# A change to a kernel

A Trainium2 kernel in raw Bass. Each change is traced through the code before it is run; then its result is given, and at the end why.

## The inputs

From the reference program:

~~~python
D_MODEL = 1024
BATCH = 1
SEQ = 512
DEPTH = 1
SSD_EXPAND = 2
D_INNER = SSD_EXPAND * D_MODEL
SSD_HEAD_DIM = 64
SSD_HEADS = D_INNER // SSD_HEAD_DIM
SSD_GROUPS = 8
SSD_STATE = 128
SSD_CONV = 5
SSD_CHUNK = 128
CONV_DIM = D_INNER + 2 * SSD_GROUPS * SSD_STATE
ATTN_HEAD_DIM = 64
ATTN_Q_HEADS = D_MODEL // ATTN_HEAD_DIM
ATTN_KV_HEADS = 4
ATTN_WIDTH = ATTN_Q_HEADS * ATTN_HEAD_DIM
KV_WIDTH = ATTN_KV_HEADS * ATTN_HEAD_DIM
WINDOW = 128
BLOCK = 128
N_BUCKETS = 32
MAX_DISTANCE = 128
D_FF = 4 * D_MODEL
EPS = 1e-6
IN_SPLITS = (D_INNER, CONV_DIM, 2 * SSD_HEADS, ATTN_WIDTH, KV_WIDTH, KV_WIDTH, 2 * D_MODEL)
N_IN = sum(IN_SPLITS)
N_MEM = 256
MIX_WIDTH = D_MODEL
M_HEADS = 4
M_WIDTH = MIX_WIDTH // 2
M_DV = M_WIDTH // M_HEADS
M_DK = M_DV // 2
CONV_K = 4
CHUNK = 64
F_BIAS_LO = 3.0
F_BIAS_HI = 6.0
A_HEADS = 4
A_DV = 128
A_WIDTH = A_HEADS * A_DV
Q_LORA = 256
KV_LORA = 128
NOPE_DIM = 128
ROPE_DIM = 64
A_QK = NOPE_DIM + ROPE_DIM
ROPE_THETA = 10000.0
X_HEADS = 4
def setup_inputs(seed=0):
    out = dict(first_inputs(seed))
    for name, value in second_inputs(seed + 1).items():
        if name != "x":
            out[name + "_2"] = value
    return out
def setup_inputs(seed=0):
    import zlib
    import numpy as np
    out = dict(_drawn_inputs(seed))
    spreads = {}
    factors = {'d_skip': 2.787,
     'attn_sink': 8.0,
     'norm_mix_g_2': 4.614,
     'conv_b_2': 7.895,
     'b_igate_2': 64.0,
     'm_out_g_2': 8.0,
     'cq_norm_g_2': 8.0,
     'ckv_norm_g_2': 6.325,
     'qk_norm_q_2': 8.0,
     'qk_norm_k_2': 8.0,
     'a_out_g_2': 7.409,
     'norm_x_g_2': 8.0,
     'norm_mem_g_2': 8.0,
     'xq_norm_g_2': 8.0,
     'xk_norm_g_2': 8.0,
     'norm_ffn_g_2': 4.51}
    for name, (base, spread) in spreads.items():
        noise = np.random.default_rng([zlib.crc32(name.encode()), seed]).standard_normal(out[name].shape)
        drawn = base * np.exp(spread * noise) if base else spread * noise
        out[name] = __import__('jax').numpy.asarray(drawn.astype(out[name].dtype))
    for name, factor in factors.items():
        out[name] = (out[name] * factor).astype(out[name].dtype)
    return out
~~~

## The kernel

This version passes the check below. Parts that the changes do not touch are left out, as marked.

~~~python
from contextlib import ExitStack
import numpy as np
import concourse.bass as bass
from concourse import mybir
F32 = mybir.dt.float32
F32R = mybir.dt.float32r
I32 = mybir.dt.int32
ALU = mybir.AluOpType
ACT = mybir.ActivationFunctionType
AX = mybir.AxisListType
P = 128
S = 512
T = S // P
D = 1024
DB = D // P
# ... lines 16 to 30 left out
M_HEADS, M_DV, M_DK = 4, 128, 64
CONV2 = 4
IF0, CQ0, CKV0, KR0, IN2 = 1536, 1544, 1800, 1928, 1992
A_HEADS, NOPE, ROPE, A_DV = 4, 128, 64, 128
A_QK = NOPE + ROPE
# ... lines 36 to 38 left out
def build_program(nc, io, out):
    ctx = ExitStack()
    with ctx:
# ... lines 42 to 53 left out
        with nc.sbuf_tensor("a_free_hi", [P, 16, S], F32) as a_free_hi, nc.sbuf_tensor("a_free_lo", [P, 16, S], F32) as a_free_lo:
# ... lines 55 to 58 left out
        arena = sb("arena", [P, ARENA])
        banks = [ctx.enter_context(nc.psum_tensor(f"bank{i}", [P, 512], F32)) for i in range(8)]
        ident = sb("ident", [P, P])
# ... lines 62 to 76 left out
        def A(off, n):
            return arena[:, off:off + n]
# ... lines 79 to 89 left out
        def colv(name, i=0, n=1, p0=0, p1=P):
            c = col_at[name] + i
            return cols[p0:p1, c:c + n]
# ... lines 93 to 169 left out
        class Linear:
            made = []
            panels = blocks = 0
            def __init__(self, n, kb, w, offs, src):
                self.n, self.kb, self.w, self.offs, self.src = n, kb, w, offs, src
                self.parts = 1
                self.pieces = None
                self.p0, self.b0, self.nb = Linear.panels, Linear.blocks, len(offs)
                Linear.panels += n
                Linear.blocks += n * len(offs)
                Linear.made.append(self)
# ... lines 181 to 183 left out
        w_in2 = rows_of(io["w_in_2"][0])
        def column_panels(w, c0, n, width=256):
            return lambda i: w[:, :, bass.ds(i * width + c0, width)]
# ... lines 187 to 198 left out
        L_ssd = []
        for g in range(GROUPS):
            L_ssd.append((pair(B0 + g * STATE, C0 + g * STATE, STATE),
                          Linear(1, DB, 256, [0, 128], column_panels(w_in, XBC0 + g * 256, 1)),
                          Linear(1, DB, 256, [0, 128], column_panels(w_in, g * 256, 1))))
        L_gate_ssd = Linear(4, DB, 256, [0, 128], column_panels(w_in, GATE0, 4))
        L_ssd_out = tall(io["w_ssd_out"][0], 0, D)
        L_attn, L_gate_attn = [], []
        def gate_panel(b):
            return Linear(1, DB, P, [0], column_panels(w_in, GATE0 + D + b * P, 1, P))
        for g in range(KV_HEADS):
            L_attn.append((Linear(1, DB, 256, [0, 128], column_panels(w_in, Q0 + g * 256, 1)),
                           pair(K0 + g * 64, V0 + g * 64, 64)))
            Linear.blocks += 1
# ... lines 213 to 218 left out
        def mlp_linears(w1, w2):
            w1v = rows_of(w1)
            out = []
            for half in range(2):
                out.append((Linear(8, DB, 256, [0, 128], column_panels(w1v, half * 2048, 8)),
                            tall(w2, half * 16, D)))
            return out
# ... lines 226 to 239 stand in the diff
        L_gate_m.append(Linear(1, DB, 256, [0, 128], column_panels(w_in2, 1280, 1)))
        L_out2 = full(io["w_out_2"][0], D)
        L_kvx = full(io["wkv_x_2"][0], D)
        L_qx = full(io["wq_x_2"][0], 512)
        wo_x = rows_of(io["wo_x_2"][0])
        L_ox = Linear(2, 4, 512, [0, 128, 256, 384], column_panels(wo_x, 0, 2, 512))
# ... lines 246 to 248 left out
        split_ready = sem("split_ready")
        acc_ready = sem("acc_ready")
        acc_free = sem("acc_free")
# ... lines 252 to 262 left out
        def landed_at(panel):
            return 16 * sum(L.parts * len([i for i in range(L.n) if L.p0 + i <= panel and (panel - L.p0 - i) % 2 == 0])
                            for L in Linear.made)
# ... lines 266 to 283 left out
        def pe_panel(pe, L, i, j0, X, koff=0, ntok=S, only=None, ready=None, ks=None):
            xh, xl = X
            idx = L.p0 + i
            slot = (L.p0 + j0) % 2
            ks = ks or range(L.kb)
            if ks[0] == 0:
                pe.wait_ge(split_ready, idx + 1)
            for j, off in enumerate(L.offs):
                if only is not None and j != only:
                    continue
                blk = L.b0 + i * L.nb + j
                bank = banks[(L.b0 + j0 * L.nb + j) % 4]
                if (not isinstance(blk, int) or blk >= 4) and ks[0] == 0:
                    pe.wait_ge(acc_free, blk - 3)
                for k in ks:
                    c = k * L.w + off
                    wh, wl = w_hi[:, slot, c:c + P], w_lo[:, slot, c:c + P]
                    if ready and j == j0 == 0:
                        pe.wait_ge(*ready(k))
                    for n, (a, b) in enumerate(((wh, xh), (wh, xl), (wl, xh))):
                        mm = pe.matmul(bank[:, 0:ntok], a, b[:, koff + k, 0:ntok],
                                       start=(k == 0 and n == 0), stop=(k == L.kb - 1 and n == 2))
                if ks[-1] == L.kb - 1:
                    mm.then_inc(acc_ready, 1)
        def pe_panel_rows(pe, L, i, X, ready, koff=0):
# ... lines 309 to 311 left out
            pe.wait_ge(split_ready, L.p0 + i + 1)
# ... lines 313 to 329 left out
        def pe_panel_tokens(pe, L, i, j0, X, only=None, width=None):
            xh, xl = X
            slot = (L.p0 + j0) % 2
            width = width or L.w
            pe.wait_ge(split_ready, L.p0 + i + 1)
            for j in range(T // 2):
                if only is not None and j != only:
                    continue
                blk = L.b0 + i * L.nb + j
                pe.wait_ge(acc_free, blk - 3)
                for t in range(2):
                    tok = slice((2 * j + t) * P, (2 * j + t + 1) * P)
                    for k in range(L.kb):
                        wh, wl = (w[:, slot, k * width:(k + 1) * width] for w in (w_hi, w_lo))
                        for n, (a, b) in enumerate(((xh, wh), (xl, wh), (xh, wl))):
                            mm = pe.matmul(banks[blk % 4][:, t * width:(t + 1) * width], a[:, k, tok], b,
                                           start=(k == 0 and n == 0), stop=(k == L.kb - 1 and n == 2))
                mm.then_inc(acc_ready, 1)
        def pe_linear(pe, L, X, koff=0, ntok=S, ready=None):
# ... lines 349 to 357 left out
        def acc(L, b, p0=0, p1=P, n=S):
# ... lines 359 to 366 left out
        h_x = (h_hi, h_lo)
        a_x = (a_hi, a_lo)
        a_upper_x = (a_hi[:, 8:16, :], a_lo[:, 8:16, :])
        tp_ready, tp_hi, tp_free = sem("tp_ready"), sem("tp_hi"), sem("tp_free")
        tp_n = {"pe": 0, "act": 0, "dve": 0}
        def pe_to_features(pe, src, tiles, nb, ring=banks[4:8], ready=None, first=0):
            for b in range(first, nb):
# ... lines 374 to 377 left out
                if b >= len(ring):
                    pe.wait_ge(tp_free, n + 1 - len(ring))
# ... lines 380 to 382 left out
        def act_to_features(act, dst, d0, nb, gain, tiles, ring=banks[4:8], first=0):
            for b in range(first, nb):
                n = tp_n["act"]
                tp_n["act"] += 1
                act.wait_ge(tp_ready, n + 1)
                scale = gain(b) if gain else 1.0
                act.activation(dst[0][:, d0 + b, 0:tiles * P], ring[b % len(ring)][:, 0:tiles * P], ACT.Copy,
                               scale=scale).then_inc(tp_hi, 1)
        def dve_to_features(dve, dst, d0, nb, gain, tiles, ring=banks[4:8], first=0):
            for b in range(first, nb):
# ... lines 393 to 402 left out
                ins.then_inc(tp_free, 1)
# ... lines 404 to 417 left out
        def dve_row_stats(dve, n, width, per=1):
# ... lines 419 to 425 left out
            dve.tensor_scalar(var[:, 0:n], src, 1.0 / width, EPS, ALU.mult, ALU.add).then_inc(rs_var, 1)
# ... lines 427 to 471 left out
        def root_act(act):
            nx_n["root"] += 1
            act.wait_ge(nx_sum, nx_n["root"])
            act.activation(nstat, banks[4][:, 0:T], ACT.Sqrt, scale=1.0 / D, bias=eps_col).then_inc(nx_root, 1)
# ... lines 476 to 489 left out
        def unscaled_act(act, gain, ready, dst=h_x, slow=False):
            for b in range(DB):
                act.wait_ge(*ready(b))
                act.activation(dst[0][:, b, :], xT[:, b, :], ACT.Copy, scale=colv(gain, b)).then_inc(nx_hi, 1)
# ... lines 494 to 502 left out
        def unscaled_dve(dve, gain, b, dst=h_x):
            dve.wait_ge(nx_hi, nx_n["hd"] + 1)
            nx_n["hd"] += 1
            dve.scalar_tensor_tensor(dst[1][:, b, :], xT[:, b, :], colv(gain, b), dst[0][:, b, :].bitcast(F32), ALU.mult, ALU.subtract).then_inc(nx_lo, 1)
# ... lines 507 to 532 left out
        def post_dve(dve, post_gain, gain):
            root_dve(dve)
            for b in range(DB + 2):
                if b < DB:
                    dve.scalar_tensor_tensor(YA[:, b, :], YA[:, b, :], colv(post_gain, b), NROW[:], ALU.mult, ALU.mult).then_inc(nx_post, 1)
# ... lines 538 to 554 left out
        def start_scale_act(act):
            act.wait_ge(x_rstd, 1)
            for t in range(2, T):
                act.activation(XIN[:, t, :], XIN[:, t, :], ACT.Copy, scale=rstd[:, t:t + 1]).then_inc(x_scaled, 1)
# ... lines 559 to 585 left out
        def act_evac(act, L, dst):
            for b in range(L.n * L.nb):
                act.wait_ge(acc_ready, L.b0 + b + 1)
                act.activation(dst(b), acc(L, b), ACT.Copy).then_inc(acc_free, 1)
# ... lines 590 to 616 left out
        def dt_stage_act(act):
            act.wait_ge(acc_ready, L_dt.b0 + 1)
            act.activation(dtT[0:64, :], acc(L_dt, 0, 0, 64), ACT.Copy).then_inc(acc_free, 1)
            act.activation(tmps[7][:, 0:64], colv("a_log", 0, 64), ACT.Exp).then_inc(dt_act, 1)
            act.wait_ge(dt_dve, 1)
            act.activation(tmps[2], tmps[1], ACT.Exp).then_inc(dt_act, 1)
# ... lines 623 to 625 left out
            act.activation(OUTD, banks[5][:, 0:256], ACT.Exp).then_inc(dt_act, 1)
            act.activation(STW, banks[5][:, 256:512], ACT.Exp).then_inc(dt_act, 1)
# ... lines 628 to 703 left out
        def conv_center_act(act, g, b):
# ... lines 705 to 707 left out
            act.activation(PB[g % 2][:, b, :], acc(L, j), ACT.Identity, scale=colv(f"conv_w{CONV // 2}", cb),
                           bias=colv("conv_b", cb)).then_inc(conv_raw, 1)
# ... lines 710 to 734 left out
        TOK = ((0, 4), (2, 7), (3, 5))
        def tok_pe(pe, g, which):
            for n in which:
                b, bank = TOK[n]
# ... lines 739 to 746 left out
        def tok_act(act, g, which):
            x_ = XTOK[g % 2]
            dsts = (btok, x_[:, :, 0:128], x_[:, :, 128:256])
            for n in which:
                b, bank = TOK[n]
                act.wait_ge(gt_ready, 3 * g + n + 1)
                act.activation(dsts[n], banks[bank][:].rearrange(t_f, t=T), ACT.Copy).then_inc(gt_done, 1)
# ... lines 754 to 806 left out
        def chunk_out_pe(pe, g, c):
# ... lines 808 to 811 left out
            if c == 0:
                pe.wait_ge(tp_free, tp_n["pe"])
# ... lines 814 to 823 left out
        def chunk_act(act, g, c):
# ... lines 825 to 828 left out
            act.activation(EX, banks[4][:], ACT.Exp).then_inc(df_exp, 1)
# ... lines 830 to 866 left out
        def chunk_out_dve(dve, g, c):
# ... lines 868 to 873 left out
            dve.wait_ge(acc_free, L_ssd[g][2].b0 + 2)
# ... lines 875 to 911 left out
        def gate_act(act, L, b, dst, c0):
            act.wait_ge(acc_ready, L.b0 + b + 1)
            act.activation(dst, acc(L, b), ACT.Sigmoid, bias=colv("b_gate", c0 + b)).then_inc(acc_free, 1)
# ... lines 915 to 920 left out
        def ssd_block_pe(pe, g, b):
            if g < GROUPS:
                L, j = ssd_block(L_ssd[g], b)
                (pe_panel if b < 4 else pe_panel_tokens)(pe, L, 0, 0, h_x, only=j)
            else:
                pe_panel(pe, L_gate_ssd, b // 2, b // 2, h_x, only=b % 2)
        def ssd_stage_pe(pe):
# ... lines 928 to 938 left out
                        pe.wait_ge(st_done, 3 * g + 3)
                        gnorm_pe(pe, g - 1)
                    for b in PE_BLOCKS[c]:
                        ssd_block_pe(pe, g + 1, b)
                    chunk_out_pe(pe, g, c)
            for b in range(6, DB):
# ... lines 945 to 951 stand in the diff
            act.wait_ge(raw_landed[slot], landed_at(L.p0 + i))
            act.wait_ge(acc_ready, last_block(L.p0 + i - 2))
            act.activation(w_hi[:, slot, 0:size], raw[:, slot, 0:size], ACT.Copy).then_inc(high_by_act, 1)
        def ssd_stage_act(act):
            for b in range(4):
                conv_center_act(act, 0, b)
# ... lines 958 to 961 left out
            for g in range(GROUPS):
                conv_act(act, g, 5)
                tok_act(act, g, (0, 1))
                if g + 1 < GROUPS:
                    split_high_act(act, L_ssd[g + 1][1])
                tok_act(act, g, (2,))
                preload(act, ACT.Sqrt if g else ACT.Exp)
                if g:
                    gnorm_act(act, g - 1)
                for c in range(T):
                    chunk_act(act, g, c)
                    if g + 1 < GROUPS and c == 0:
                        split_high_act(act, L_ssd[g + 1][2])
                    if g + 2 < GROUPS and c == 2:
                        split_high_act(act, L_ssd[g + 2][0])
# ... lines 977 to 1028 left out
        def ssd_out_act(act):
# ... lines 1030 to 1032 left out
            for b in range(DB):
                act.wait_ge(mt_ready, b + 1)
                act.activation(MEMT[:, b, :], banks[4 + b % 4][:, 0:N_MEM], ACT.Copy, scale=colv("norm_mem", b)).then_inc(mt_read, 1)
# ... lines 1036 to 1101 left out
        def attn_act(act, units, mem, hooks=None):
            n0 = at_base["act"]
            at_base["act"] += len(units)
            def probs(u):
# ... lines 1106 to 1110 left out
                act.activation(L, L, ACT.Exp, scale=-1.0, bias=stat[:, s:s + 1], accum_out=stat[:, s + 1:s + 2]).then_inc(at_p, 1)
            def copy(u):
# ... lines 1113 to 1117 left out
                act.activation(mem[1][n % 2][:, 0:w["n"]], turn_bank[:, 0:w["n"]], ACT.Copy).then_inc(at_c, 1)
# ... lines 1119 to 1167 left out
        def bias_act(act):
            act.wait_ge(br_ready, 1)
            act.activation(bias_row[0:16, :], banks[7][0:16, :], ACT.Copy, scale=8.0).then_inc(br_done, 1)
# ... lines 1171 to 1212 left out
        def window_pe(pe):
# ... lines 1214 to 1217 left out
            def parts(u, L, b=0):
# ... lines 1219 to 1233 left out
        def window_q_act(act, g, b):
            L = L_attn[g][0]
            act.wait_ge(acc_ready, L.b0 + b + 1)
            for i, rows in enumerate(HALVES):
                act.activation(QS[g % 2][rows, 2 * b + i, :], acc(L, b)[rows], ACT.Copy).then_inc(wq_hi, 1)
# ... lines 1239 to 1246 left out
        def window_kv_act(act, g):
# ... lines 1248 to 1251 left out
            act.activation(VT[64:128, :], acc(L, 0, 64, 128), ACT.Copy).then_inc(wk_hi, 1)
# ... lines 1253 to 1259 left out
        def window_v_act(act, g):
            L = L_attn[g][1]
            act.wait_ge(acc_ready, L.b0 + 2)
            act.activation(VTOK[g % 2], acc(L, 1)[:, 0:256].rearrange("p (t f) -> p t f", t=T), ACT.Copy).then_inc(acc_free, 1)
# ... lines 1264 to 1331 left out
        def mix_act(act):
            for b in range(DB):
                act.wait_ge(mixed, b + 1)
                act.activation(a_hi[:, 8 + b, :], YS[:, b, :], ACT.Copy).then_inc(mix_hi, 1)
# ... lines 1336 to 1339 left out
            for t in range(T):
                act.dma_start(colv("pos", t).bitcast(I32), io["positions_2"][0, t * P:(t + 1) * P].rearrange("(p o) -> p o", o=1)).then_inc(pos_loaded, 16)
            preload(act, ACT.Sqrt)
            for b in range(DB):
                act.wait_ge(acc_ready, L_o.b0 + b + 1)
                act.activation(YA[:, b, :], acc(L_o, b), ACT.Copy).then_inc(acc_free, 1)
# ... lines 1346 to 1348 left out
        def mix_dve(dve):
            def low(b):
# ... lines 1351 to 1385 left out
        def mlp_act(act, k):
            for half in range(2):
                L1, L2 = L_mlp[k][half]
                def high(b):
                    act.wait_ge(acc_free, L1.b0 + b + 1)
                    act.activation(a_hi[:, b, :], SQR[b % 2], ACT.Copy).then_inc(ml_hi, 1)
# ... lines 1392 to 1410 left out
        def mlp_dve(dve, k):
            for half in range(2):
                L1, L2 = L_mlp[k][half]
                n0 = 32 * k + 16 * half
                def low(b):
# ... lines 1416 to 1419 left out
                for b in range(16):
# ... lines 1421 to 1425 left out
                    low(b)
# ... lines 1427 to 1440 left out
        def split_act(act, src, d, n=S):
            sp_n["act"] += 1
            act.activation(a_hi[:, d, 0:n], src, ACT.Copy).then_inc(sp_hi, 1)
        def split_dve(dve, src, d, n=S):
            sp_n["dve"] += 1
            dve.wait_ge(sp_hi, sp_n["dve"])
            dve.tensor_tensor(a_lo[:, d, 0:n], src, a_hi[:, d, 0:n].bitcast(F32), ALU.subtract).then_inc(sp_lo, 1)
        def flat(t, b0, n):
            return t[:, b0:b0 + n, :].rearrange("p b s -> p (b s)")
        QM = A(0, 1024).rearrange("p (b s) -> p b s", b=2)
# ... lines 1451 to 1458 stand in the diff
        OM = A(7444, 2048).rearrange("p (t f) -> p t f", t=T)
        CONV_IN = [a_free_hi[:, b, :] for b in (13, 14, 5, 6)]
        GCOL = small[:, 72:88].rearrange("p (t h) -> p t h", t=T)
        NCOL = small[:, 88:104].rearrange("p (t h) -> p t h", t=T)
        EOFF = (0, 512, 896, 1152)
        EWS = [EW, flat(a_free_hi, 8, 3)]
# ... lines 1465 to 1467 left out
        AQ, BQ = (a_free_hi[:, 11, 256 * i:256 * (i + 1)].rearrange("p (t f) -> p t f", t=T) for i in range(2))
        AK, BK = (w.rearrange("p (t f) -> p t f", t=T) for w in (A(4096, 256), a_free_hi[:, 4, 0:256]))
        CQT = A(7444, 1024).rearrange("p (t f) -> p t f", t=T)
        CKT = A(8468, 768).rearrange("p (t f) -> p t f", t=T)
        KX = a_free_hi[:, 15, 0:256].rearrange("p (t f) -> p t f", t=T)
        KR2 = a_free_hi[:, 12, :].rearrange("p (t f) -> p t f", t=T)
        TURNED = [A(o, 256).rearrange("p (h f) -> p h f", h=A_HEADS) for o in (4096, 9492)]
        QT = [flat(t, 0, 3)[:, 768 * i:768 * (i + 1)] for t in (a_free_hi, a_free_lo) for i in range(2)]
        RT = [A(3072 + 256 * t, 256) for t in range(T)]
        KT = [RING[0], RING[1], a_free_lo[:, 3, :], a_free_hi[:, 15, :]]
        SQUARES = [a_free_hi[:, 3, :], a_free_hi[:, 12, :]]
        K_SQUARES = [a_free_hi[:, b, 256 * i:256 * (i + 1)].rearrange("p (h f) -> p h f", h=2) for b in (3, 12) for i in range(2)]
        VL = flat(a_free_lo, 11, 4).rearrange("p (h t f) -> p h t f", h=A_HEADS, t=T)
        QN, KN = a_free_hi[:, 4:8, :], a_free_lo[:, 4:8, :]
        QR, KR = a_free_hi[:, 13:15, :], a_free_lo[:, 15, :]
        OA = A(0, 2048).rearrange("p (t f) -> p t f", t=T)
        free6 = [t[:, b, :] for t in (a_free_hi, a_free_lo) for b in (8, 9, 10)]
        AMEM = free6[0:4], free6[4:6]
        MEMB = A(2048, 2048)
        ml = {k: sem("ms_" + k) for k in ("gates", "rows", "conv", "uc", "qk", "act", "dve", "pe", "arg", "exp", "w", "num", "out", "bc", "head", "ss", "root")}
        lt = {k: sem("lt_" + k) for k in ("ang", "sin", "table", "ss", "root", "inverse", "low", "kr", "red", "qn", "k", "kn", "turn", "kept")}
# ... lines 1489 to 1513 left out
        def rope_tables_act(act):
            act.wait_ge(lt["ang"], 1)
            k, c = A(2176, 128), A(2304, 128)
            for dst, src, sign in ((SINM, k, -1.0), (SINP, k, 1.0), (COS, c, 1.0)):
                act.activation(dst.rearrange("p t f -> p (t f)"), src, ACT.Sin, scale=sign).then_inc(lt["sin"], 1)
# ... lines 1519 to 1559 left out
        def conv_act2(act, b):
            act.wait_ge(ml["conv"], b + 1)
            act.activation(RING[b % 2], RING[b % 2], ACT.Silu).then_inc(ml["uc"], 1)
            act.wait_ge(ml["uc"], b + 1)
            split_act(act, RING[b % 2], b)
        def gates_in_act(act):
            act.wait_ge(acc_ready, L_if.b0 + 1)
            act.activation(GATE_ROWS, acc(L_if, 0, 0, 2 * M_HEADS), ACT.Copy).then_inc(acc_free, 1)
        def gates_dve(dve):
            r2, e, u, lnu, d1, m, lf = GATE_PARTS
            f = GATES[:, :, M_HEADS:2 * M_HEADS]
            dve.wait_ge(ml["gates"], 1)
            for t in range(T):
                ins = dve.scalar_tensor_tensor(GATES[:, t, :], banks[4][:, 8 * t:8 * t + 8], nstat[:, t:t + 1], colv("if_bias", 0, 8), ALU.mult, ALU.add)
            dve_link(ins)
            dve.scalar_tensor_tensor(r2, f, -1.0, f, ALU.mult, ALU.min).then_inc(ml["dve"], 1)
            dve.wait_ge(ml["act"], 1)
            dve.tensor_scalar(u, e, 1.0, None, ALU.add).then_inc(ml["dve"], 1)
            dve.wait_ge(ml["dve"], 2)
            dve.wait_ge(ml["act"], 2)
            softplus_tail(dve, e, u, lnu, d1, m, e)
            dve.scalar_tensor_tensor(lf, f, 0.0, e, ALU.min, ALU.subtract).then_inc(ml["dve"], 1)
        def gate_rows_dve(dve):
            r2, r3, r4, r5 = ROW
            dve.wait_ge(ml["rows"], 1)
            zero = cmask[0:4, 0:1].broadcast_to([4, S])
            dve_link(dve.tensor_tensor_scan(r4, banks[5][0:4, :], zero, 0.0, ALU.add, ALU.add))
            dve_link(dve.tensor_tensor(r2, banks[6][0:4, :], r4, ALU.subtract))
            dve_link(dve.tensor_tensor_scan(r3, r2, r2, 0.0, ALU.max, ALU.max))
            dve_link(dve.tensor_tensor(r5, r4, r3, ALU.add))
            dve_link(dve.tensor_scalar(r3, r3, -1.0, None, ALU.mult))
            dve.drain().then_inc(ml["dve"], 1)
        def gates_act(act):
            r2, e, u, lnu = GATE_PARTS[0:4]
            act.wait_ge(ml["dve"], 1)
            act.activation(e, r2, ACT.Exp).then_inc(ml["act"], 1)
            act.wait_ge(ml["dve"], 2)
            act.activation(lnu, u, ACT.Ln).then_inc(ml["act"], 1)
        def tokens_act(act, L, i, dst, func=ACT.Copy, width=None, only=None):
            width = width or L.w
            for j in range(T // 2):
                if only is not None and j != only:
                    continue
                act.wait_ge(acc_ready, L.b0 + i * L.nb + j + 1)
                for t in range(2):
                    row = 2 * j + t
                    out_ = dst(row)
                    src = acc(L, i * L.nb + j)[:, t * width:(t + 1) * width]
                    if len(out_.shape) == 3:
                        src = src.rearrange("p (h f) -> p h f", h=out_.shape[1])
                    ins = act.activation(out_, src, func, scale=nstat[:, row:row + 1])
                ins.then_inc(acc_free, 1)
        def cq_act(act, j):
# ... lines 1613 to 1625 stand in the diff
                ins = act.activation(lstat[:, c:c + T], lstat[:, c:c + T], ACT.Sqrt, scale=1.0 / n, bias=eps_col)
            ins.then_inc(lt["root"], 1)
        def low_rank_scale_act(act):
            act.wait_ge(lt["inverse"], 1)
            for t in range(T):
                act.activation(CQT[:, t, :], CQT[:, t, :], ACT.Copy, scale=lstat[:, t:t + 1])
            for t in range(T):
                ins = act.activation(CKT[:, t, 0:128], CKT[:, t, 0:128], ACT.Copy, scale=lstat[:, 4 + t:5 + t])
            ins.then_inc(lt["low"], 1)
        def low_rank_dve(dve):
# ... lines 1636 to 1638 left out
            dve_link(dve.tensor_tensor(KX, CKT[:, :, 128:192], lstat[:, 8:12].unsqueeze(2).broadcast_to([P, T, ROPE]), ALU.mult))
            dve.wait_ge(lt["table"], 8)
            rotate_dve(dve, KX, TURNED[1], AK, BK, [KR2[:, :, 0:64], KR2[:, :, 64:128]]).then_inc(lt["kr"], 1)
        def q_block_act(act, i):
            t, j = i // 2, i % 2
            bank = acc(L_uq, i, 0, P, 384)
            act.wait_ge(acc_ready, L_uq.b0 + i + 1)
            act.activation(QT[t][:, j * 384:(j + 1) * 384], bank, ACT.Copy)
            if i >= 2:
                act.wait_ge(lt["red"], i - 1)
            act.activation(SQUARES[i % 2][:, 0:384], bank, ACT.Square).then_inc(acc_free, 1)
        def q_root_act(act, t):
            act.wait_ge(lt["red"], 2 * t + 2)
            c = 12 + 8 * t
            act.activation(lstat[:, c:c + 4], lstat[:, c:c + 4], ACT.Sqrt, scale=1.0 / NOPE, bias=eps_col)
            act.activation(lstat[:, c + 4:c + 8], lstat[:, c + 4:c + 8], ACT.Sqrt, scale=1.0 / ROPE, bias=eps_col).then_inc(lt["root"], 1)
        def q_sums_dve(dve, i):
            t, j = i // 2, i % 2
            c = 12 + 8 * t + 2 * j
            dve.wait_ge(acc_free, L_uq.b0 + i + 1)
            sq = SQUARES[i % 2][:, 0:384].rearrange("p (h f) -> p h f", h=2)
            dve.tensor_reduce(lstat[:, c:c + 2], sq[:, :, 0:NOPE], AX.X, ALU.add)
            dve.tensor_reduce(lstat[:, c + 4:c + 6], sq[:, :, NOPE:A_QK], AX.X, ALU.add).then_inc(lt["red"], 1)
        def q_norm_dve(dve, t):
            c = 12 + 8 * t
            q = QT[t].rearrange("p (h f) -> p h f", h=A_HEADS)
            dve.wait_ge(lt["root"], t + 2)
# ... lines 1666 to 1673 stand in the diff
            t, j = i // 2, i % 2
            kv = acc(L_ukv, i).rearrange("p (h f) -> p h f", h=2)
            act.wait_ge(acc_ready, L_ukv.b0 + i + 1)
            act.activation(KT[t][:, j * 256:(j + 1) * 256].rearrange("p (h f) -> p h f", h=2), kv[:, :, 0:NOPE], ACT.Copy)
            act.activation(VL[:, 2 * j:2 * j + 2, t, :], kv[:, :, NOPE:256], ACT.Copy)
            act.wait_ge(lt["red"], 2 * T + max(i - 3, 0))
            act.activation(K_SQUARES[i % 4], kv[:, :, 0:NOPE], ACT.Square).then_inc(acc_free, 1)
        def k_sums_dve(dve, i):
            t, j = i // 2, i % 2
            c = 44 + 4 * t + 2 * j
            dve.wait_ge(acc_free, L_ukv.b0 + i + 1)
            dve.tensor_reduce(lstat[:, c:c + 2], K_SQUARES[i % 4], AX.X, ALU.add).then_inc(lt["red"], 1)
        def k_root_act(act):
            act.wait_ge(lt["red"], 4 * T)
            act.activation(lstat[:, 44:60], lstat[:, 44:60], ACT.Sqrt, scale=1.0 / NOPE, bias=eps_col).then_inc(lt["root"], 1)
# ... lines 1689 to 1697 left out
        def turn_pe(pe, f):
            if f >= 4:
                pe.wait_ge(lt["kept"], 6 if 6 <= f < 9 else f - 2 if f == 9 else f - 3)
            bank = turned_bank(f)
            if f < 4:
                pe.wait_ge(lt["qn"], f + 1)
                parts = [(h * P, QT[f][:, h * A_QK:h * A_QK + NOPE]) for h in range(A_HEADS)]
            elif f < 6:
                first = 2 * (f - 4)
                pe.wait_ge(lt["qn"], first + 2)
                parts = [(c * 256 + n * P, RT[first + n][:, c * P:(c + 1) * P]) for c in range(2) for n in range(2)]
            else:
                pe.wait_ge(lt["kn"], f - 5)
                parts = [(h * P, KT[f - 6][:, h * P:(h + 1) * P]) for h in range(A_HEADS)]
            for c, part in parts:
                mm = pe.transpose(bank[:, c:c + P], part, ident[:])
            mm.then_inc(lt["turn"], 1)
        def turned_act(act, f):
            act.wait_ge(lt["turn"], f + 1)
            bank = turned_bank(f)
            if 4 <= f < 6:
                first = 256 * (f - 4)
                act.activation(QR[:, :, first:first + 256], bank[:].rearrange("p (c s) -> p c s", c=2), ACT.Copy).then_inc(lt["kept"], 1)
            else:
                dst, gain, t = (QN, "qn", f) if f < 4 else (KN, "kn", f - 6)
                act.activation(dst[:, :, t * P:(t + 1) * P], bank[:].rearrange("p (h f) -> p h f", h=A_HEADS), ACT.Copy,
                               scale=colv(gain)).then_inc(lt["kept"], 1)
        def up_pe(pe, L, i, k0, width):
            t, j = i // 2, i % 2
            blk = L.b0 + i
            tok = slice(t * P, (t + 1) * P)
            pe.wait_ge(acc_free, blk - 3)
            for k in range(L.kb):
                c = k * L.w + j * width
                wh, wl = (w[:, L.p0 % 2, c:c + width] for w in (w_hi, w_lo))
                for n, (a, b) in enumerate(((a_hi, wh), (a_lo, wh), (a_hi, wl))):
                    mm = pe.matmul(banks[blk % 4][:, 0:width], a[:, k0 + k, tok], b, start=(k == 0 and n == 0), stop=(k == L.kb - 1 and n == 2))
            mm.then_inc(acc_ready, 1)
        def mlstm_pe(pe):
# ... lines 1737 to 1749 stand in the diff
                pe.wait_ge(acc_free, blk - 3)
                slot, c = L_low.p0 % 2, QK0 + h * P
# ... lines 1752 to 1766 stand in the diff
            pe_to_features(pe, CKT, T, 1, banks[6:7])
            pe.wait_ge(lt["kr"], 1)
# ... lines 1769 to 1788 stand in the diff
            pe_panel_tokens(pe, L_gate_m[1], 0, 0, h_x, only=0)
            mlstm_bc_pe(pe, 0)
            pe_panel_tokens(pe, L_gate_m[1], 0, 0, h_x, only=1)
            for f in range(6, 10):
                turn_pe(pe, f)
            pe.wait_ge(acc_free, L_gate_m[1].b0 + 2)
            for h in range(M_HEADS):
# ... lines 1796 to 1803 left out
                if h + 1 < M_HEADS:
                    mlstm_bc_pe(pe, h + 1)
                else:
                    pe.wait_ge(ml["exp"], 4 * M_HEADS)
                if h == 0:
                    pe.wait_ge(lt["kept"], 10)
                for bj in range(T):
# ... lines 1811 to 1814 left out
                    for bs in range(bj + 1):
                        c = EOFF[bs] + (bj - bs) * P
                        mm = pe.matmul(banks[2 + bj][:, 0:129], EWS[h % 2][:, c:c + P], VM[:, bs, h + 1, :], start=(bs == 0), stop=(bs == bj))
                    mm.then_inc(ml["num"], 1)
        def mlstm_bc_pe(pe, h):
# ... lines 1820 to 1823 left out
            pe.matmul(banks[7][:], ident[0:4, h:h + 1].broadcast_to([4, P]), ROW[1], start=True, stop=True).then_inc(ml["bc"], 1)
# ... lines 1825 to 1829 left out
        def mlstm_exp_act(act, h):
            act.wait_ge(ml["arg"], h + 1)
            if h >= 2:
                act.wait_ge(ml["num"], 4 * (h - 1))
            for bs in range(T):
                c, n, g = EOFF[bs], S - bs * P, GCOL[:, bs, h:h + 1]
                ins = act.activation(EWS[h % 2][:, c:c + P], MDIAG[h % 2][:, bs * P:(bs + 1) * P], ACT.Exp, bias=g)
                if n > P:
# ... lines 1838 to 1888 stand in the diff
            tokens_act(act, L_gate_m[1], 0, lambda t: OM[:, t, 256:512], ACT.Sigmoid, only=0)
            preload(act, ACT.Exp)
            mlstm_exp_act(act, 0)
            tokens_act(act, L_gate_m[1], 0, lambda t: OM[:, t, 256:512], ACT.Sigmoid, only=1)
            preload(act, ACT.Exp)
            for f in range(6, 10):
                turned_act(act, f)
            for h in range(M_HEADS):
                if h + 1 < M_HEADS:
# ... lines 1898 to 1900 left out
                for bj in range(T):
                    u = 4 * h + bj
                    act.wait_ge(ml["out"], u + 1)
                    act.activation(a_free_hi[:, h, bj * P:(bj + 1) * P], VM[:, bj, h, 0:128], ACT.Square, accum_out=ss[:, u:u + 1])
            act.drain().then_inc(ml["ss"], 1)
            act.wait_ge(ml["ss"], 1)
            act.activation(rstd[:, 0:16], ss[:, 0:16], ACT.Sqrt, scale=1.0 / M_DV, bias=eps_col).then_inc(ml["root"], 1)
        def mlstm_dve(dve):
# ... lines 1909 to 1924 stand in the diff
            dve_link(dve.tensor_scalar(MMASK, m_gt[:].bitcast(F32), NEG, None, ALU.mult))
            mlstm_arg_dve(dve, 0)
            for h in range(M_HEADS):
                for bs in range(T):
                    u = 4 * h + bs
                    n = S - bs * P
# ... lines 1931 to 1934 left out
                if h + 1 < M_HEADS:
# ... lines 1936 to 1942 left out
                dve_link(dve.tensor_tensor(size, size, NCOL[:, :, h], ALU.max))
                dve_link(dve.reciprocal(inverse, size))
                for bj in range(T):
                    dve.tensor_scalar(VM[:, bj, h, 0:128], banks[2 + bj][:, 0:128], inverse[:, bj:bj + 1], None, ALU.mult).then_inc(ml["out"], 1)
# ... lines 1947 to 1955 left out
        def latent_units():
            units = []
            for h in range(A_HEADS):
                rows = slice(64 * (h % 2), 64 * (h % 2) + 64)
# ... lines 1960 to 1968 left out
        def latent_pe(pe):
            first = tp_n["pe"]
            hooks = {HEAD_AT["turn"] + h: [lambda h=h: pe_to_features(pe, OM, T, h + 1, OM_RING, counted(ml["head"], 0), first=h)] for h in range(4)}
            pe.wait_ge(ml["out"], 4 * M_HEADS)
            attn_pe(pe, latent_units(), AMEM, hooks)
            pe.wait_ge(tp_free, first + 4)
# ... lines 1975 to 2014 left out
        def memory_pool(pool):
            memory = MEMB.rearrange("p (b s) -> p b s", b=DB)
            pool.wait_ge(mem_loaded, 16)
            pool.wait_ge(acc_ready, L_gate_m[1].b0 + 2)
# ... lines 2019 to 2021 left out
        def sums_pe(pe, col, squares, p0=0, tiles=T):
# ... lines 2023 to 2036 left out
        def scale_dve(dve, n, outs, p0=0, tiles=T):
# ... lines 2038 to 2090 left out
        def kvx_act(act, b):
            act.wait_ge(acc_ready, L_kvx.b0 + b + 1)
            dst = XK[:, b, :] if b < X_HEADS else XVT[:, b - X_HEADS, :]
            act.activation(dst, acc(L_kvx, b, 0, P, N_MEM), ACT.Copy).then_inc(acc_free, 1)
        def cross_act(act):
# ... lines 2096 to 2106 left out
            for b in range(4):
                act.wait_ge(xa_v, b + 1)
                act.activation(XV[:, :, b * P:(b + 1) * P], banks[5 + b % 2][:, 0:N_MEM].rearrange("p (t f) -> p t f", t=X_TILES),
                               ACT.Copy).then_inc(xa_vt, 1)
            act.wait_ge(la["sum"], 2 * X_HEADS)
            act.activation(lstat[:, 0:cross_cols], SUM_BANK[:, 0:cross_cols], ACT.Sqrt, scale=1.0 / X_HD, bias=eps_col).then_inc(la["root"], 1)
# ... lines 2113 to 2139 left out
        def _(sp):
            cols_sync(sp, first_cols, first_cols_loaded)
            for L in Linear.made:
# ... lines 2143 to 2145 left out
                def load(i, j0):
                    idx = L.p0 + i
                    slot = (L.p0 + j0) % 2
                    if not isinstance(idx, int) or idx >= 2:
                        sp.wait_ge(split_ready, idx - 1)
                    dst = raw[:, slot, 0:L.kb * L.w].rearrange("p (k n) -> p k n", k=L.kb)
                    if L.pieces:
                        for at, k, width, c, n, src in L.pieces:
                            part = raw[:, slot, at:at + k * width].rearrange("p (k n) -> p k n", k=k)[:, :, c:c + n]
                            sp.dma_start(part, src).then_inc(raw_landed[slot], 16)
# ... lines 2156 to 2169 left out
        def _(pool):
# ... lines 2171 to 2195 left out
            def split(idx, slot, size, landed, free):
# ... lines 2197 to 2203 left out
                if by_act:
                    pool.wait_ge(high_by_act, HIGH_BY_ACT.index(idx) + 1)
                high = idx - sum(p < (idx if isinstance(idx, int) else L.p0) for p in HIGH_BY_ACT)
                for k in range(0 if by_act else PIECES):
                    part = slice(k * n, (k + 1) * n)
                    pool.tensor_tensor(w_hi[:, slot, part], raw[:, slot, part], one[:].broadcast_to([P, n]), ALU.mult).then_inc(split_hi, 1)
                for k in range(PIECES):
                    part = slice(k * n, (k + 1) * n)
# ... lines 2212 to 2214 left out
                ins.then_inc(split_ready, 1)
# ... lines 2216 to 2326 left out
def kernel(**inputs):
# ... lines 2328 to 2331 left out
    for name, a in {**inputs, **constants()}.items():
        a = np.ascontiguousarray(a)
        arrays[f"in_{name}"] = a
        io[name] = nc.dram_tensor(f"in_{name}", a.shape, mybir.dt.from_np(a.dtype), kind="ExternalInput").ap()
# ... lines 2336 to 2339 left out
~~~

## The check

Each version is built for the chip and then run in the instruction-level simulator with its race detector on. The run must end, and the outputs must be finite and agree with the reference within bounds. A version can fail by a data race, a semaphore race, a deadlock, NaN or inf, wrong values, a read of memory that it has not written, or a refusal by the build. The simulator fills memory that was never written with NaN and refuses most reads of bytes that still belong to an earlier tile.

## Change 1, to the kernel above

~~~diff
--- before.py
+++ after.py
@@ -226,14 +226,15 @@
         L_mlp = [mlp_linears(io["w_mlp_in"][0], io["w_mlp_out"][0])]
         L_u = Linear(2, DB, 256, [0, 128], column_panels(w_in2, 0, 2))
         L_cq = Linear(1, DB, 256, [0, 128], lambda i: w_in2[:, :, CQ0:CQ0 + 256])
-        L_if = Linear(1, DB, P, [0], lambda i: w_in2[:, :, IF0:IF0 + P])
+        L_va = Linear(1, DB, 256, [0, 128], column_panels(w_in2, 512, 1))
         L_low = Linear(1, DB, 256, [0] * (T // 2 + M_HEADS), None)
         LOW_W, QK0 = 192, DB * 192
         L_low.parts = 3
         L_low.pieces = [(0, DB, LOW_W, 0, LOW_W, w_in2[:, :, CKV0:IN2])]
         for n, w in enumerate(("wq_m_2", "wk_m_2")):
             L_low.pieces.append((QK0, M_HEADS, P, n * 64, 64, io[w][0].rearrange("h p e -> p h e")))
-        L_v = Linear(2, DB, 256, [0, 128], column_panels(w_in2, 512, 2))
+        L_vb = Linear(1, DB, 256, [0, 128], column_panels(w_in2, 768, 1))
+        L_if = Linear(1, DB, P, [0], lambda i: w_in2[:, :, IF0:IF0 + P])
         L_uq = Linear(1, 2, 768, [0] * 2 * T, lambda i: rows_of(io["w_uq_2"][0]))
         L_gate_m = [Linear(1, DB, 256, [0, 128], column_panels(w_in2, 1024, 1))]
         L_ukv = Linear(1, 1, 1024, [0] * 2 * T, lambda i: rows_of(io["w_ukv_2"][0]))
@@ -945,7 +946,7 @@
                 ssd_block_pe(pe, GROUPS, b)
             pe.wait_ge(y_done, 4 * GROUPS)
             gnorm_pe(pe, GROUPS - 1)
-        HIGH_BY_ACT = list(range(L_ssd[1][1].p0, L_gate_ssd.p0)) + [L_low.p0, L_v.p0, L_v.p0 + 1] + [L.p0 for L in L_gate_m]
+        HIGH_BY_ACT = list(range(L_ssd[1][1].p0, L_gate_ssd.p0)) + [L.p0 for L in (L_va, L_low, L_vb, *L_gate_m)]
         high_by_act = sem("high_by_act")
         def split_high_act(act, L, i=0):
             slot, size = (L.p0 + i) % 2, L.kb * L.w
@@ -1451,8 +1452,8 @@
         KM = A(1024, 1024).rearrange("p (b s) -> p b s", b=2)
         RING = [A(2048, 512), A(2560, 512)]
         EW = A(3072, 1280)
-        ROW = [r[0:4, :] for r in (EW[:, 0:512], A(4352, 512), EW[:, 512:1024], RING[0])]
-        GATE_ROWS = a_free_hi[0:2 * M_HEADS, 15, :]
+        ROW = [r[0:4, :] for r in (a_free_hi[:, 13, :], A(4352, 512), a_free_hi[:, 14, :], RING[0])]
+        GATE_ROWS = a_free_hi[0:2 * M_HEADS, 13, :]
         GATES = A(9236, 32).rearrange("p (t g) -> p t g", t=T)
         GATE_PARTS = [A(9268 + 16 * i, 16).rearrange("p (t h) -> p t h", t=T) for i in range(7)]
         VM = A(4864, T * 5 * 129).rearrange("p (t h f) -> p t h f", t=T, h=5)
@@ -1613,13 +1614,13 @@
             tokens_act(act, L_cq, 0, lambda t: CQT[:, t, :], only=j)
         def ckv_act(act, j):
             tokens_act(act, L_low, 0, lambda t: CKT[:, t, :], width=LOW_W, only=j)
-        def low_rank_squares_act(act):
-            act.wait_ge(acc_free, L_low.b0 + 2)
+        def low_rank_squares_act(act, parts):
             unused = flat(a_free_hi, 4, 4)
-            for c, n, src in ((0, 256, CQT), (4, 128, CKT[:, :, 0:128]), (8, 64, CKT[:, :, 128:192])):
+            for c, n, src in parts:
                 for t in range(T):
                     w = 128 * (c + t)
                     act.activation(unused[:, w:w + n] if c else a_free_lo[:, 4 + t, 0:n], src[:, t, :], ACT.Square, accum_out=lstat[:, c + t:c + t + 1])
+        def low_rank_root_act(act):
             act.drain().then_inc(lt["ss"], 1)
             act.wait_ge(lt["ss"], 1)
             for c, n in ((0, 256), (4, 128), (8, 64)):
@@ -1666,8 +1667,6 @@
             dve_link(dve.reciprocal(lstat[:, c:c + 8], lstat[:, c:c + 8]))
             dve.tensor_tensor(q[:, :, 0:NOPE], q[:, :, 0:NOPE], lstat[:, c:c + 4].unsqueeze(2).broadcast_to([P, A_HEADS, NOPE]), ALU.mult)
             dve_link(dve.tensor_tensor(TURNED[0], q[:, :, NOPE:A_QK], lstat[:, c + 4:c + 8].unsqueeze(2).broadcast_to([P, A_HEADS, ROPE]), ALU.mult))
-            if t == 0:
-                dve.wait_ge(ml["pe"], 1)
             tables = (w[:, t:t + 1, :].broadcast_to([P, A_HEADS, ROPE]) for w in (AQ, BQ))
             rotate_dve(dve, TURNED[0], TURNED[1], *tables, [RT[t].rearrange("p (h f) -> p h f", h=A_HEADS)]).then_inc(lt["qn"], 1)
         def k_block_act(act, i):
@@ -1737,13 +1736,8 @@
             pe_panel_rows(pe, L_u, 0, h_x, normed("mix2"))
             pe_panel_with_root(pe, L_u, 1)
             pe_panel_tokens(pe, L_cq, 0, 0, h_x)
-            pe_panel(pe, L_if, 0, 0, h_x)
-            pe_panel_tokens(pe, L_low, 0, 0, h_x, only=0, width=LOW_W)
-            pe.wait_ge(acc_free, L_if.b0 + 1)
-            for t in range(T):
-                mm = pe.transpose(banks[4][:, 8 * t:8 * t + 8], GATE_ROWS[:, t * P:(t + 1) * P], ident[0:8, 0:8])
-            mm.then_inc(ml["gates"], 1)
-            pe_panel_tokens(pe, L_low, 0, 0, h_x, only=1, width=LOW_W)
+            pe_panel_tokens(pe, L_va, 0, 0, h_x)
+            pe_panel_tokens(pe, L_low, 0, 0, h_x, width=LOW_W)
             pe.wait_ge(sp_lo, 4)
             for h in range(M_HEADS):
                 blk = L_low.b0 + T // 2 + h
@@ -1752,15 +1746,8 @@
                 for n, (a, b) in enumerate(((w_hi, a_hi), (w_hi, a_lo), (w_lo, a_hi))):
                     mm = pe.matmul(banks[blk % 4][:], a[:, slot, c:c + P], b[:, h, :], start=(n == 0), stop=(n == 2))
                 mm.then_inc(acc_ready, 1)
-            pe_panel_tokens(pe, L_v, 0, 0, h_x, only=0)
-            pe.wait_ge(ml["dve"], 3)
-            for bank, part in ((banks[5], GATE_PARTS[6]), (banks[6], GATES[:, :, 0:M_HEADS])):
-                for t in range(T):
-                    mm = pe.transpose(bank[0:M_HEADS, t * P:(t + 1) * P], part[:, t, :], ident[:])
-            mm.then_inc(ml["rows"], 1)
-            pe_panel_tokens(pe, L_v, 0, 0, h_x, only=1)
-            pe_panel_tokens(pe, L_v, 1, 1, h_x, only=0)
-            pe.wait_ge(ml["dve"], 4)
+            pe_panel_tokens(pe, L_vb, 0, 0, h_x)
+            pe_panel(pe, L_if, 0, 0, h_x)
             pe.wait_ge(lt["low"], 1)
             low = tp_n["pe"]
             pe_to_features(pe, CQT, T, 2, banks[4:6])
@@ -1769,20 +1756,29 @@
             for t in range(T):
                 mm = pe.transpose(banks[7][:, t * P:(t + 1) * P], KR2[:, t, :], ident[:])
             mm.then_inc(lt["kr"], 1)
-            pe_panel_tokens(pe, L_v, 1, 1, h_x, only=1)
+            pe.wait_ge(acc_free, L_if.b0 + 1)
+            pe.wait_ge(tp_free, low + 1)
+            for t in range(T):
+                mm = pe.transpose(banks[4][:, 8 * t:8 * t + 8], GATE_ROWS[:, t * P:(t + 1) * P], ident[0:8, 0:8])
+            mm.then_inc(ml["gates"], 1)
+            pe.wait_ge(split_ready, L_uq.p0 + 1)
             pe.wait_ge(tp_free, low + 3)
+            for i in range(2 * T):
+                up_pe(pe, L_uq, i, 8, 384)
+            pe.wait_ge(ml["dve"], 3)
+            for bank, part in ((banks[5], GATE_PARTS[6]), (banks[6], GATES[:, :, 0:M_HEADS])):
+                for t in range(T):
+                    mm = pe.transpose(bank[0:M_HEADS, t * P:(t + 1) * P], part[:, t, :], ident[:])
+            mm.then_inc(ml["rows"], 1)
+            pe_panel_tokens(pe, L_gate_m[0], 0, 0, h_x)
+            pe.wait_ge(split_ready, L_ukv.p0 + 1)
+            for i in range(2 * T):
+                up_pe(pe, L_ukv, i, 10, 512)
             pe.wait_ge(ml["act"], 3)
             for r, c in ((0, 0), (2, 16)):
                 for t in range(T):
                     mm = pe.transpose(banks[6][:, c + t * 4:c + t * 4 + 4], ROW[r][:, t * P:(t + 1) * P], ident[0:4, 0:4])
             mm.then_inc(ml["pe"], 1)
-            pe.wait_ge(split_ready, L_uq.p0 + 1)
-            for i in range(2 * T):
-                up_pe(pe, L_uq, i, 8, 384)
-            pe_panel_tokens(pe, L_gate_m[0], 0, 0, h_x)
-            pe.wait_ge(split_ready, L_ukv.p0 + 1)
-            for i in range(2 * T):
-                up_pe(pe, L_ukv, i, 10, 512)
             pe.wait_ge(ml["act"], 4)
             for f in range(6):
                 turn_pe(pe, f)
@@ -1838,51 +1834,54 @@
                     ins = act.activation(EWS[h % 2][:, c + P:c + n], banks[7][:, (bs + 1) * P:S], ACT.Exp, bias=g)
                 ins.then_inc(ml["exp"], 1)
         def mlstm_act(act):
+            split_high_act(act, L_va)
             conv_act2(act, 0)
             cq_act(act, 0)
             conv_act2(act, 1)
             cq_act(act, 1)
             split_high_act(act, L_low)
             conv_act2(act, 2)
-            gates_in_act(act)
-            split_high_act(act, L_v, 0)
+            conv_act2(act, 3)
+            for j in range(2):
+                tokens_act(act, L_va, 0, lambda t: VM[:, t, 1:3, 0:128], only=j)
+                if j == 0:
+                    act.wait_ge(acc_free, L_cq.b0 + 2)
+                    low_rank_squares_act(act, [(0, 256, CQT)])
+            split_high_act(act, L_vb)
             ckv_act(act, 0)
-            conv_act2(act, 3)
-            gates_act(act)
             ckv_act(act, 1)
-            low_rank_squares_act(act)
             for h in range(M_HEADS):
                 act.wait_ge(acc_ready, L_low.b0 + T // 2 + h + 1)
                 p0 = 64 * (h % 2)
                 act.activation(QM[p0:p0 + 64, h // 2, :], acc(L_low, T // 2 + h, 0, 64), ACT.Copy)
                 act.activation(KM[p0:p0 + 64, h // 2, :], acc(L_low, T // 2 + h, 64, P), ACT.Copy).then_inc(acc_free, 1)
-            split_high_act(act, L_v, 1)
+            low_rank_squares_act(act, [(4, 128, CKT[:, :, 0:128]), (8, 64, CKT[:, :, 128:192])])
+            low_rank_root_act(act)
+            tokens_act(act, L_vb, 0, lambda t: VM[:, t, 3:5, 0:128], only=0)
             low_rank_scale_act(act)
-            for i in range(2):
-                for j in range(2):
-                    if i and j:
-                        act_to_features(act, a_x, 8, 2, lambda b: colv("cq", b), T, banks[4:6])
-                        act_to_features(act, a_x, 10, 1, lambda b: colv("ckv"), T, banks[6:7])
-                        act.wait_ge(lt["kr"], 2)
-                        act.activation(KR, banks[7][:], ACT.Copy)
-                    tokens_act(act, L_v, i, lambda t: VM[:, t, 2 * i + 1:2 * i + 3, 0:128], only=j)
-                if i == 0:
-                    act.wait_ge(ml["dve"], 4)
-                    act.activation(ROW[2], ROW[3], ACT.Exp, scale=-1.0).then_inc(ml["act"], 1)
+            tokens_act(act, L_vb, 0, lambda t: VM[:, t, 3:5, 0:128], only=1)
+            gates_in_act(act)
+            act_to_features(act, a_x, 8, 2, lambda b: colv("cq", b), T, banks[4:6])
+            act_to_features(act, a_x, 10, 1, lambda b: colv("ckv"), T, banks[6:7])
+            act.wait_ge(lt["kr"], 2)
+            act.activation(KR, banks[7][:], ACT.Copy)
             split_high_act(act, L_gate_m[0])
             for i in range(2 * T):
                 q_block_act(act, i)
-                if i == 0:
-                    act.wait_ge(ml["pe"], 1)
-                    act.activation(GCOL, banks[6][:, 0:16].rearrange("p (t h) -> p t h", t=T), ACT.Copy)
-                    act.activation(NCOL, banks[6][:, 16:32].rearrange("p (t h) -> p t h", t=T), ACT.Copy).then_inc(ml["act"], 1)
+                if i == 1:
+                    gates_act(act)
                 if i >= 3 and i % 2:
                     q_root_act(act, (i - 3) // 2)
             q_root_act(act, T - 1)
             tokens_act(act, L_gate_m[0], 0, lambda t: OM[:, t, 0:256], ACT.Sigmoid)
             split_high_act(act, L_gate_m[1])
+            act.wait_ge(ml["dve"], 4)
+            act.activation(ROW[2], ROW[3], ACT.Exp, scale=-1.0).then_inc(ml["act"], 1)
             for i in range(2 * T):
                 k_block_act(act, i)
+            act.wait_ge(ml["pe"], 1)
+            act.activation(GCOL, banks[6][:, 0:16].rearrange("p (t h) -> p t h", t=T), ACT.Copy)
+            act.activation(NCOL, banks[6][:, 16:32].rearrange("p (t h) -> p t h", t=T), ACT.Copy).then_inc(ml["act"], 1)
             for f in range(6):
                 turned_act(act, f)
             k_root_act(act)
@@ -1909,16 +1908,16 @@
             ones_v = VM[:, :, :, 128:129]
             dve.memset(ones_v, 1.0)
             conv_dve2(dve)
-            gates_dve(dve)
-            gate_rows_dve(dve)
             low_rank_dve(dve)
             dve_to_features(dve, a_x, 8, 2, lambda b: colv("cq", b), T, banks[4:6])
             dve_to_features(dve, a_x, 10, 1, lambda b: colv("ckv"), T, banks[6:7])
+            gates_dve(dve)
             for i in range(2 * T):
                 q_sums_dve(dve, i)
                 if i >= 3 and i % 2:
                     q_norm_dve(dve, (i - 3) // 2)
             q_norm_dve(dve, T - 1)
+            gate_rows_dve(dve)
             for i in range(2 * T):
                 k_sums_dve(dve, i)
             k_norm_dve(dve)
~~~

### Trace

1. Hunks in order.
- Panels: L_v (two panels) becomes L_va before L_low and L_vb after it. L_if moves behind L_vb. This touches panel slots, block numbers, acc_ready and acc_free.
- HIGH_BY_ACT becomes L_va, L_low, L_vb and both L_gate_m.
- ROW[0] and ROW[2] leave EW for a_free_hi blocks 13 and 14. GATE_ROWS goes from block 15 to 13.
- The squares are split into a `parts` argument plus low_rank_root_act, and the wait on acc_free L_low.b0+2 is gone.
- q_norm_dve loses its `ml["pe"]` wait.
- mlstm_pe is reordered over banks 4 to 7: gates after the KR2 transposes, rows after uq, ROW columns after ukv. It gains a wait on tp_free low+1.
- mlstm_act and mlstm_dve are reordered to match.

2. Numbering. Let cq.b0 = c. Then va = c+2..3, low = c+4..9, vb = c+10..11, if = c+12, uq = c+13..20, gm0 = c+21..22, ukv = c+23..30, gm1 = c+31..32. With u at panels p and p+1: cq p+2, va p+3, low p+4, vb p+5, if p+6, uq p+7, gm0 p+8, ukv p+9, gm1 p+10. HIGH_BY_ACT ascends, and the split_high_act calls run va, low, vb, gm0, gm1, so `HIGH_BY_ACT.index(idx) + 1` matches. The column starts 512 and 768 equal the old two panels, and the VM destinations 1:3 and 3:5 equal the old `2 * i + 1:2 * i + 3`.

3. Can the new first line of mlstm_act, `split_high_act(act, L_va)`, block? It waits for acc_ready of panel p+1, the last u block. That block needs acc_free u.b0, which earlier stages give. The printed act code before the change began with conv_act2(0), so no act work for u1 was displaced. The body of pe_panel_with_root is left out. No cycle shows.

4. PE through low. va0 needs acc_free c-1 and va1 needs c. low0 (c+4) needs c+1 and low1 needs c+2, given by cq_act 0 and 1, which come before act's later waits. Head 0 (c+6) needs c+3 (va0), head 1 needs va1, head 2 needs ckv0 and head 3 needs c+6 (ckv1). Act runs va0, squares, va1, split vb (waits for va's last block, c+3), ckv0, ckv1, heads. `pe.wait_ge(sp_lo, 4)` needs conv_act2(3), now before va. All of these advance.

5. Is the CQT square read safe? Act waits on acc_free c+2 before it. The va0 increment is issued earlier on the same in-order engine and makes c+3, but act follows conv_act2(3), and FIFO completion puts cq1's increment first. The wait therefore implies that CQT has landed.

6. Now the removed wait. The squares of CKT read what ckv_act(0) and (1) wrote, and same-engine order alone is no visibility guarantee. Between them act waits on acc_ready for head 3. PE head 3 has blk = c+9 and does `pe.wait_ge(acc_free, blk - 3)`, that is c+6, which only ckv1's increment completes. The chain ckv1, acc_free, PE, acc_ready, act orders the read. The output scratch is blocks 5 and 6 for c = 4 and 8, and CONV_IN there was consumed before conv_act2(3). BK in block 4 starts below word 512 and is not hit.

7. vb, if and low. vb0 needs head 0, vb1 head 1, if head 2. Act does squares, root (its own drain and wait), vb0, scale (waits for inverse), vb1, gates_in. DVE reaches low_rank_dve straight after conv_dve2, so inverse does not depend on gates. PE issues L_if before `pe.wait_ge(lt["low"], 1)`, so gates_in_act can proceed.

8. GATE_ROWS in block 13: CONV_IN[0] is block 13. Its last reader is DVE's conv, and act has passed ml["conv"] 4 before gates_in_act. KX in block 15 no longer meets GATE_ROWS.

9. Banks. CQT goes to banks 4 and 5, CKT to 6, KR2 to 7. Gate transposes overwrite bank 4 after `pe.wait_ge(tp_free, low + 1)`. DVE gives that increment after tp_hi, so both readers of bank 4 are done. Rows go to banks 5 and 6 after tp_free low+3 and ml["dve"] 3. ROW columns go to bank 6 after ml["act"] 3, which follows ml["dve"] 4, when gate_rows_dve has drained. turn_pe waits for ml["act"] 4, which lies behind the KR copy out of bank 7. No bank meets two engines.

10. The gate exchange could close a loop. DVE enters gates_dve before q_sums(0). Act does q_block 0 and 1 with no wait on red, then gates_act waits for ml["dve"] 1 and 2. DVE gets ml["gates"] from PE before up_pe, so it answers. Act's i=2 then waits for red 1, which q_sums(0) gives after gates_dve. PE's uq i=4 needs acc_free c+14, given by q_block 0. No loop.

11. Rows. PE issues rows after uq i=7, which needs q_block 4. Act's q_block 7 and its roots need only DVE q_sums. DVE's gate_rows waits for ml["rows"], which PE has behind ml["dve"] 3. Then PE does gm0, whose blocks act frees, and ukv, while act waits for ml["dve"] 4. ukv i=3 needs acc_free c+23 (gm0 freed), and i=4 needs k_block 0, behind the exp, which DVE feeds independently. k_block i=4 waits for red 9, from k_sums(0). PE then waits for ml["act"] 3, already due. Act waits for ml["pe"] 1 only after all eight k_blocks. It terminates.

12. Is the dropped `ml["pe"]` wait in q_norm_dve needed? RT covers 3072 to 4096. Old ROW[0] and ROW[2] were inside that range; the new ones are not. ROW[1] is 4352 to 4864 and TURNED[0] ends at 4352. Nothing that PE still has to read is overwritten.

13. ROW[3] is RING[0], and KT[0] is the same memory. Act reads ROW[3] in the Exp, then writes KT[0] in k_block 0: read before write on a strict FIFO engine. DVE's r5 write precedes ml["dve"] 4. QR overwrites blocks 13 and 14 in turned_act 4 and 5, after ml["pe"] 1. ROW[0] takes block 13 from GATE_ROWS after ml["rows"], later in PE order than the gate transposes.

14. OM's first half for gm0 overwrites CQT and CKT. Act has passed tp_ready and lt["kr"] 2. OM's t=3 second half (9236 to 9492) hits GATES only at gm1, after the row transposes. VM is written earlier than before, at 4864 to 7444. The printed buffers leave that range free, but the places of SINM, COS, MDIAG and MMASK are left out.

15. SQUARES[1] and KR2 share block 12, and the act wait on lt["kr"] 2 precedes q_block 1. GCOL and NCOL are written later than before. The exps come after turn_pe's wait on ml["act"] 4, and DVE's NCOL read comes behind PE work later still.

16. Weighing. No printed line gives a failure. The riskiest new access is the CKT squares without their own wait, closed by `pe.wait_ge(acc_free, blk - 3)` for head 3. The residual doubt is the earlier VM write against unseen buffers. The forecast is a pass.

Verdict before the run: it passes the check (chance of passing: 83 in 100).

### Result

The version failed with a data race.

~~~text
RaceCondition: Single-core race (core 0)
WRITE(arena) without proper synchronization with prior op READ(arena) which is Activation instruction #782, but this WRITE is only synchronized with Activation instructions through #776.
Prior Instruction I-4373 : ACT Activation wait:S[ms_dve]>=4 out=[dt.float32@a_free_hi_set+7168:[[8192, 4], [1, 512]]] in=[dt.float32@arena_set+2048:[[10240, 4], [1, 512]], 0, -1, 0] func=ActivationFunctionType.Exp  update:S[ms_act]++1
Current Instruction I-4375 : ACT Activation wait:S[acc_ready]>=181 out=[dt.float32@arena_set+2048:[[10240, 128], [1, 256]]] in=[dt.float32@bank0_set:[[512, 128], [256, 2], [1, 128]], 0, 1, 0] func=ActivationFunctionType.Copy 
~~~

## Trying a fix

The message sets Activation's write of arena+2048 against Activation's own read there, #782; the write is synchronized only through #776. The current instruction waits for acc_ready 181 and fills `KT[0][:, 0:256]` in `k_block_act(act, 0)`. The prior one is `act.activation(ROW[2], ROW[3], ACT.Exp, scale=-1.0)`. `ROW[3]` is rows 0 to 3 of `RING[0]`, which is `KT[0]`. Change 1 moved that Exp directly before the k blocks. Block 0 waits for its matmul, which needs nothing from the Exp, so step 13's strict FIFO order does not supply completion. A repair that leaves `ROW[3]` in `KT[0]` must make Activation see the Exp complete before block 0. The Exp raises `ml["act"]` to 3, after two increments in `gates_act`. One self-wait before the loop also covers block 1's half of `KT[0]`; `KT[3]` in block 15 no longer meets gate rows.

~~~diff
--- before.py
+++ after.py
@@ -1878,4 +1878,5 @@
             act.wait_ge(ml["dve"], 4)
             act.activation(ROW[2], ROW[3], ACT.Exp, scale=-1.0).then_inc(ml["act"], 1)
+            act.wait_ge(ml["act"], 3)
             for i in range(2 * T):
                 k_block_act(act, i)
~~~

The wait for 3 needs both `gates_act` increments and the Exp's own, all issued earlier on Activation, so it cannot deadlock, and it orders the read before both writes to `KT[0]`. The fourth increment comes after it. No count or space changes. The risk is a later fault that this one hid, around the late `GCOL` and `NCOL` copies or in left-out mask and argument code. The printed chain through `ml["pe"]` and `ml["act"]` 4 looks sound. Chance of passing: 84 in 100.

The patched version passed the check.

The run confirms that Activation's own wait for `ml["act"]` 3 closes the reported pair; the patched version was not run on a chip. It cures the fault: the read has completed before either write to `KT[0]`. It gives up the overlap of the Exp with `k_block_act(act, 0)` and keeps all of change 1. The same wait could stand in `k_block_act`, before its first write at i = 0.

## Why change 1 failed

The checker does not let program order on act order a read before a later write. In the passing kernel `pe.wait_ge(ml["act"], 3)`, then ml["pe"] and act's wait for it in q_block 0's turn, supplied the order. The Trainium skill's ScalarE page gives overlap of back-to-back ACTIVATEs, and other pages strict FIFO. The failure shown is the race detector's; no run on a chip shows a wrong value from this pair.

The trace in hindsight. Step 13 found the exact pair and closed it with "read before write on a strict FIFO engine". That assumed that issue order orders completed accesses. Step 6 had refused the same argument ("same-engine order alone is no visibility guarantee") and looked for a semaphore chain. The same search for k_block 0 finds both `pe.wait_ge(ml["act"], 3)` and `act.wait_ge(ml["pe"], 1)` placed after the blocks they would have to precede. Step 11 had even written down that last order, as a deadlock question only.

Step 11 also miscounts: uq i=7 is block c+20 and needs acc_free c+17, which q_block 3 gives, not q_block 4. This is harmless. Step 5 likewise leans on "FIFO completion", but there act waits for `acc_free` c+2, which cq1's increment completes, act's own waits on `ml["uc"]` in `conv_act2` stand between cq1 and va0, and the patched version passes with it. Step 16 ranked the CKT squares as riskiest, although their chain was closed by a semaphore and step 13's was not. Its "No printed line gives a failure" is false for the same reason: both accesses of the reported pair are printed.

To carry over. When a reordering moves a wait past a write into aliased memory, look for a semaphore chain from the earlier read's completion to that write, even when both are on ScalarE; queue order does not satisfy this race detector.
